# A change to a kernel

A Trainium2 kernel in Tile for eight cores. Each change is traced through the code before it is run; then its result is given, and at the end why.

## The inputs

From the reference program:

~~~python
D_MODEL = 1024
BATCH = 1
SEQ = 256
DEPTH = 2
CONV_DIM = 512
CONV_WIDTH = 31
SB_HEADS = 8
SB_HEAD_DIM = 64
SB_DIM = SB_HEADS * SB_HEAD_DIM
SB_BLOCK = 128
GLA_HEADS = 4
GLA_DK = 128
GLA_DV = 128
GLA_KDIM = GLA_HEADS * GLA_DK
GLA_VDIM = GLA_HEADS * GLA_DV
GLA_GATE_RANK = 16
GLA_GATE_TAU = 16.0
GLA_CHUNK = 64
N_BRANCH = 3
IN_SIZES = (2 * CONV_DIM, 3 * SB_DIM, GLA_KDIM, GLA_KDIM, GLA_VDIM, GLA_VDIM, GLA_GATE_RANK, N_BRANCH * D_MODEL)
IN_COLS = 2 * CONV_DIM + 3 * SB_DIM + 2 * GLA_KDIM + 2 * GLA_VDIM + GLA_GATE_RANK + N_BRANCH * D_MODEL
D_FF = 2816
N_EXPERTS = 8
TOP_K = 2
D_FF_EXPERT = 3584
N_ADA = 6
EPS = 1e-6
kernel_name = 'hybrid_gated_conv_stickbreak_gla_moe'
_drawn_inputs = setup_float32
def setup_float32(seed: int = 0) -> dict:
    key = jax.random.key(0)
    ks = iter(jax.random.split(key, 40))
    def nrm(shape, scale):
        return jax.random.normal(next(ks), shape, jnp.float32) * scale
    def gain(shape):
        return 1.0 + nrm(shape, 0.02)
    L = DEPTH
    ND = (DEPTH + 1) // 2
    NM = DEPTH // 2
    return {
        'x': nrm((BATCH, SEQ, D_MODEL), 1.0),
        'c': nrm((BATCH, D_MODEL), 1.0),
        'ada_w': nrm((L, D_MODEL, N_ADA * D_MODEL), 0.5 * D_MODEL ** -0.5),
        'ada_b': nrm((L, N_ADA * D_MODEL), 0.02),
        'mix_pre_g': gain((L, D_MODEL)),
        'mix_post_g': gain((L, D_MODEL)),
        'ffn_pre_g': gain((L, D_MODEL)),
        'ffn_post_g': gain((L, D_MODEL)),
        'w_in': nrm((L, D_MODEL, IN_COLS), D_MODEL ** -0.5),
        'gla_a2': nrm((L, GLA_GATE_RANK, GLA_KDIM), GLA_GATE_RANK ** -0.5),
        'gla_a_b': nrm((L, GLA_KDIM), 0.02),
        'conv_dw': nrm((L, CONV_WIDTH, CONV_DIM), CONV_WIDTH ** -0.5),
        'conv_dw_b': nrm((L, CONV_DIM), 0.02),
        'conv_ln_g': gain((L, CONV_DIM)),
        'conv_ln_b': nrm((L, CONV_DIM), 0.02),
        'gla_norm_g': gain((L, GLA_VDIM)),
        'w_conv_out': nrm((L, CONV_DIM, D_MODEL), CONV_DIM ** -0.5),
        'w_sb_out': nrm((L, SB_DIM, D_MODEL), SB_DIM ** -0.5),
        'w_gla_out': nrm((L, GLA_VDIM, D_MODEL), GLA_VDIM ** -0.5),
        'w_o': nrm((L, D_MODEL, D_MODEL), D_MODEL ** -0.5),
        'ffn_w_gate': nrm((ND, D_MODEL, D_FF), D_MODEL ** -0.5),
        'ffn_w_up': nrm((ND, D_MODEL, D_FF), D_MODEL ** -0.5),
        'ffn_w_down': nrm((ND, D_FF, D_MODEL), D_FF ** -0.5),
        'router_w': nrm((NM, D_MODEL, N_EXPERTS), D_MODEL ** -0.5),
        'moe_w_gate': nrm((NM, N_EXPERTS, D_MODEL, D_FF_EXPERT), D_MODEL ** -0.5),
        'moe_w_up': nrm((NM, N_EXPERTS, D_MODEL, D_FF_EXPERT), D_MODEL ** -0.5),
        'moe_w_down': nrm((NM, N_EXPERTS, D_FF_EXPERT, D_MODEL), D_FF_EXPERT ** -0.5),
    }
def setup_float32(seed=0):
    import zlib
    import numpy as np
    out = dict(_drawn_inputs(seed))
    spreads = {}
    factors = {'mix_post_g': 2.83,
     'ffn_post_g': 4.062,
     'gla_a_b': 8.0,
     'conv_dw_b': 4.358,
     'conv_ln_g': 3.386,
     'gla_norm_g': 8.0}
    for name, (base, spread) in spreads.items():
        noise = np.random.default_rng([zlib.crc32(name.encode()), seed]).standard_normal(out[name].shape)
        drawn = base * np.exp(spread * noise) if base else spread * noise
        out[name] = __import__('jax').numpy.asarray(drawn.astype(out[name].dtype))
    for name, factor in factors.items():
        out[name] = (out[name] * factor).astype(out[name].dtype)
    return out
def setup_inputs():
    return {k: jnp.asarray(v).astype(jnp.bfloat16) for k, v in setup_float32(0).items()}
~~~

## The kernel

This version passes the check below. Parts that the changes do not touch are left out, as marked.

~~~python
from concourse import mybir
import concourse.bass as bass
F32 = mybir.dt.float32
BF = mybir.dt.bfloat16
H16 = mybir.dt.float16
AF = mybir.ActivationFunctionType
OP = mybir.AluOpType
AXL = mybir.AxisListType
AX = ("core_a", "core_b", "hbm")
HD = ("core_a", "core_b")
G8 = [list(range(8))]
EPS = 1e-6
def input_shard_spec():
    return {
        "ada_w": (None, None, AX),
        "ada_b": (None, AX),
        "gla_a2": (None, None, HD),
        "gla_a_b": (None, HD),
        "conv_dw": (None, None, AX),
        "conv_dw_b": (None, AX),
        "conv_ln_g": (None, AX),
        "conv_ln_b": (None, AX),
# ... lines 23 to 34 left out
def bc_mid(ap, n):
    p, f = ap.shape
    return ap.unsqueeze(1).broadcast_to([p, n, f])
def bc_last(ap, n):
    p, f = ap.shape
    return ap.unsqueeze(2).broadcast_to([p, f, n])
def kernel(tc, ins, outs):
    nc = tc.nc
    V, A, P, PE = nc.vector, nc.scalar, nc.gpsimd, nc.tensor
# ... lines 44 to 52 left out
    wk = wk_cm.__enter__()
    def ps(name, dt=F32, w=512):
        return psp.tile([128, w], dt, name=name, tag="bank")
    def dyn(w, base, width, stride):
        return w[:, bass.ds(pid * stride + base, width)].rearrange("(k p) f -> p k f", p=128)
    phase = [None, []]
    dep = mybir.DependencyInfo(mybir.DependencyClass.NoSync, mybir.DependencyReason.DATA)
    def after(r, *qs):
        for q in qs:
            tc.add_manual_dep(r.ins, q.ins.name, dep, reason="order")
        return r
    def busy(n, r):
        pw = ps("warm")
        for _ in range(n):
            r = after(PE.matmul(pw[:, 0:256], lhsT=idh[:], rhs=iof[:].rearrange("p a s -> p (a s)"), start=True, stop=True), r)
        return r
    def ACT(o, i, f, **kw):
        r = A.activation(o, i, f, **kw)
        if f in (AF.Exp, AF.Ln, AF.Tanh) and phase[0] is not None:
            tc.add_manual_dep(r.ins, phase[0].ins.name, dep, reason="table phase")
            phase[1].append(r)
        return r
    def set_phase(nm):
        p = A.preload_act_table_set(nm)
        for r in phase[1]:
            tc.add_manual_dep(p.ins, r.ins.name, dep, reason="table phase")
        phase[0], phase[1] = p, []
    def sigmoid(o, x):
        V.tensor_scalar_max(o, x, -80.0)
        ACT(o, o, AF.Exp, scale=-1.0)
        ACT(o, o, AF.Ln, bias=1.0)
        ACT(o, o, AF.Exp, scale=-1.0)
    def sig_mul(o, e, x):
        V.tensor_scalar_add(e, e, 1.0)
        V.reciprocal(e, e)
        V.tensor_tensor(o, x, e, OP.mult)
    def rsqrt(o, i, eps, scale=1.0):
        ACT(o, i, AF.Ln, bias=eps, scale=scale)
        ACT(o, o, AF.Exp, scale=-0.5)
    set_phase("natural_log_exp_and_others")
    zer = cst.tile([128, 128], H16, name="zer")
    V.memset(zer[:], 0.0)
    epst = cst.tile([128, 3], F32, name="epst")
    for i, v in enumerate((EPS, 1024 * EPS, 128 * EPS)):
        V.memset(epst[:, i:i + 1], v)
    onesf = cst.tile([128, 128], F32, name="onesf")
    V.memset(onesf[:], 1.0)
    negones = wk.tile([128, 128], F32, name="negones", tag="t1k", bufs=14)
    V.memset(negones[:], -1.0)
    idf = cst.tile([128, 128], F32, name="idf")
    P.affine_select(out=idf[:], in_=onesf[:], pattern=[[-1, 128]], compare_op=OP.is_equal, fill=0.0, base=0, channel_multiplier=1)
    idb = cst.tile([128, 128], BF, name="idb")
    V.tensor_copy(idb[:], idf[:])
    idh = cst.tile([128, 128], H16, name="idh")
    consts = [V.tensor_copy(idh[:], idf[:])]
    msk = cst.tile([128, 128], F32, name="msk")
    P.affine_select(out=msk[:], in_=onesf[:], pattern=[[1, 128]], compare_op=OP.is_gt, fill=0.0, base=0, channel_multiplier=-1)
    mneg = cst.tile([128, 128], BF, name="mneg")
    V.tensor_scalar(mneg[:], msk[:], 30000.0, -30000.0, OP.mult, OP.add)
    nu = cst.tile([128, 128], F32, name="nu")
    P.affine_select(out=nu[:], in_=negones[:], pattern=[[-1, 128]], compare_op=OP.is_ge, fill=0.0, base=0, channel_multiplier=1)
    nuh = cst.tile([128, 128], H16, name="nuh")
    consts.append(V.tensor_copy(nuh[:], nu[:]))
    noh = cst.tile([128, 128], H16, name="noh")
    V.memset(noh[:], -1.0)
    mg = cst.tile([128, 128], F32, name="mg")
    P.affine_select(out=mg[:], in_=onesf[:], pattern=[[1, 128]], compare_op=OP.is_ge, fill=0.0, base=0, channel_multiplier=-1)
    P.memset(mg[0:64, 64:128], 0.0)
    mgb = cst.tile([8, 8], BF, name="mgb")
    V.tensor_copy(mgb[:], mg[0:8, 0:8])
    smk = cst.tile([128, 256], F32, name="smk")
    V.memset(smk[:], 1.0)
    V.memset(smk[:].rearrange("p (n c) -> p n c", n=4)[:, :, 0:1], 0.0)
    sel = cst.tile([128, 2], F32, name="sel")
# ... lines 127 to 129 left out
    sel8 = cst.tile([128, 8, 2], F32, name="sel8")
# ... lines 131 to 133 left out
    selt = cst.tile([16, 128], F32, name="selt")
    consts.append(V.tensor_copy(selt[:], pst[0:16, 0:128]))
    ioi = cst.tile([128, 129], mybir.dt.int32, name="ioi")
    P.iota(ioi[:, 0:128], pattern=[[1, 128]], base=1, channel_multiplier=0)
    P.iota(ioi[:, 128:129], pattern=[[0, 1]], base=1, channel_multiplier=1)
    iof = cst.tile([128, 2, 128], H16, name="iof")
    V.tensor_copy(iof[:, 0, :], ioi[:, 0:128])
    V.tensor_scalar_add(iof[:, 1, :], iof[:, 0, :], 128.0)
    iop = cst.tile([128, 4], F32, name="iop")
# ... lines 143 to 145 left out
    onesb = cst.tile([128, 128], BF, name="onesb")
    V.memset(onesb[:], 1.0)
    ub = cst.tile([128, 128], BF, name="ub")
    V.tensor_tensor(ub[:], msk[:], idf[:], OP.add)
    onesh = cst.tile([8, 128], H16, name="onesh")
    V.memset(onesh[:], 1.0)
    rowsA = cst.tile([20, 128], BF, name="rowsA")
    nc.sync.dma_start(out=rowsA[0:8, :], in_=ins["c"].rearrange("o (k p) -> (o k) p", p=128))
    nc.scalar.dma_start(out=rowsA[8:20, :], in_=ins["ada_b"].rearrange("l (k p) -> (l k) p", p=128))
    xt = wk.tile([128, 2, 1024], BF, name="xt", tag="pt")
    for j in range(2):
        nc.sync.dma_start(out=xt[:, j, :], in_=ins["x"][0, 128 * j:128 * j + 128, :])
    xo = wk.tile([32, 1024], BF, name="xo")
    rows = cst.tile([64, 128], BF, name="rows")
    rows2 = cst.tile([72, 128], BF, name="rows2")
# ... lines 161 to 163 left out
    rows3 = cst.tile([2, 128], BF, name="rows3")
    a2b = cst.tile([16, 2, 128], BF, name="a2b")
    P.dma_start(out=rows3[:], in_=ins["gla_a_b"][:, :])
    for i, n in enumerate(["mix_pre_g", "mix_post_g", "ffn_pre_g", "ffn_post_g"]):
        P.dma_start(out=rows[16 * i:16 * i + 16, :], in_=ins[n].rearrange("l (k p) -> (l k) p", p=128))
    P.dma_start(out=a2b[:], in_=ins["gla_a2"].rearrange("l r c -> r l c"))
    rwb = cst.tile([128, 8, 8], BF, name="rwb")
    def small_loads():
        nc.sync.dma_start(out=xo[:], in_=ins["x"][0][bass.ds(pid * 32, 32), :])
# ... lines 173 to 175 left out
    def LD(out, in_):
        r = nc.sync.dma_start(out=out, in_=in_)
        if gate[0] is not None:
            tc.add_manual_dep(r.ins, gate[0].ins.name, sync_dep, reason="load window")
        if phase[0] is not None:
# ... lines 181 to 188 left out
            if i >= 0:
                tc.add_manual_dep(r.ins, flight[i][0].ins.name, sync_dep, reason="few bytes in flight")
            flight.append((r, kb))
        return r
    def block(kind):
        if kind == "a":
            return wp.tile([128, 7168], BF, name="blka", tag="blka", bufs=5)
        return wp.tile([128, 5120], BF, name="blkb", tag="blkb", bufs=4)
    def part(b, o, *dims):
        n = 1
        for q in dims:
            n *= q
        v = b[:, o:o + n]
        if len(dims) == 2:
            return v.rearrange("p (a f) -> p a f", a=dims[0])
        return v.rearrange("p (a c f) -> p a c f", a=dims[0], c=dims[1])
    def load_ada(l):
        adaw[l] = part(block("a"), 0, 8, 768)
        src = ins["ada_w"][l].rearrange("(k p) f -> p k f", p=128)
        for h in range(2):
            LD(adaw[l][:, 4 * h:4 * h + 4, :], src[:, 4 * h:4 * h + 4, :])
    W = [dict(), dict()]
    def load_mixer(l):
# ... lines 212 to 216 left out
        def mk(nm, shape):
            if nm in ("wlr", "wo"):
                return wp.tile(shape, BF, name=nm, tag=nm, bufs=1)
            n = 1
            for q in shape[1:]:
                n *= q
            w = "b" if nm in ("wgt", "wco", "wsg") else "a"
            d["n" + w] += n
            return part(d[w], d["n" + w] - n, *shape[1:])
# ... lines 226 to 229 left out
    def load_mixer_lr(l):
        w, d, mk = ins["w_in"][l], W[l], W[l]["mk"]
        d["lr"] = mk("wlr", [128, 8, 80])
        LD(d["lr"][:, :, 0:64], dyn(w, 4096, 64, 64))
        LD(d["lr"][:, :, 64:80], w[:, 4608:4624].rearrange("(k p) f -> p k f", p=128))
    def load_mixer_k(l):
        w, d, hd, mk = ins["w_in"][l], W[l], pid // 2, W[l]["mk"]
        d["qk"] = mk("wqk", [128, 8, 128])
        LD(d["qk"][:, :, 0:64], dyn(w, 1024, 64, 64))
        LD(d["qk"][:, :, 64:128], dyn(w, 1536, 64, 64))
        d["gk"] = mk("wgk", [128, 8, 128])
        LD(d["gk"][:], w[:, bass.ds(hd * 128 + 3072, 128)].rearrange("(k p) f -> p k f", p=128))
        d["gq"] = mk("wgq", [128, 8, 128])
        LD(d["gq"][:], w[:, bass.ds(hd * 128 + 2560, 128)].rearrange("(k p) f -> p k f", p=128))
    def load_mixer_v(l):
        w, d, hd, mk = ins["w_in"][l], W[l], pid // 2, W[l]["mk"]
        d["v"] = mk("wv", [128, 8, 192])
        LD(d["v"][:, :, 0:64], dyn(w, 2048, 64, 64))
        LD(d["v"][:, :, 64:128], dyn(w, 3584, 64, 64))
        oth = hd * 256 + 64 - pid * 64
        LD(d["v"][:, :, 128:192], w[:, bass.ds(nc.snap(oth + 3584, min_val=3584, max_val=4032), 64)].rearrange("(k p) f -> p k f", p=128))
    def load_gates(l, cs=(0, 1, 2)):
        w, d = ins["w_in"][l], W[l]
        if 0 in cs:
            d["gt"] = d["mk"]("wgt", [128, 8, 3, 128])
        for c in cs:
            LD(d["gt"][:, :, c, :], dyn(w, 4624 + 1024 * c, 128, 128))
# ... lines 257 to 272 left out
    def load_ffn(n):
        d = W[0]
        if n == "gate":
            d["fa"] = block("a")
        if n != "down":
            d[n] = part(d["fa"], 2816 * (n == "up"), 8, 352)
            LD(d[n][:], ins["ffn_w_" + n][0].rearrange("(k p) f -> p k f", p=128))
            return
        d["down"] = part(block("b"), 0, 3, 1024)
        wd = ins["ffn_w_down"][0]
        LD(d["down"][:, 0:2, :], wd[0:256].rearrange("(k p) f -> p k f", p=128))
        LD(d["down"][0:96, 2, :], wd[256:352])
    MOE = []
# ... lines 286 to 290 left out
        one = e if isinstance(e, int) else bass.ds(e, 1)
# ... lines 292 to 316 left out
    GU, DN = [None] * 8, [None] * 8
# ... lines 318 to 321 left out
    vec = cst.tile([128, 84], F32, name="vec")
# ... lines 323 to 327 left out
    ce = cst.tile([128, 8], F32, name="ce")
    ce_i = ACT(ce[:], cT, AF.Exp, scale=-1.0)
    cond = cst.tile([128, 8], F32, name="cond")
    sig_mul(cond[:], ce[:], cT)
    chl = cst.tile([128, 8, 2], H16, name="chl")
    V.tensor_copy(chl[:, :, 0], cond[:])
    chl_i = V.tensor_tensor(chl[:, :, 1], cond[:], chl[:, :, 0], OP.subtract)
    def gather(ev, mine, pattern, kind="repeat"):
        with tc.collective(replica_groups=G8, shared_outs=[ev], sems=1) as cc:
            (r,) = cc.sems
            inc = cc.remote_dma_broadcast_einops(ev, mine, remote_sem=r, **{kind: pattern})
            cc.wait_inc(r, inc, acquire=[ev])
    def gather2(ev, mine, pattern, kind="repeat"):
        with tc.collective(replica_groups=G8, shared_outs=list(ev), sems=len(ev)) as cc:
            inc = [cc.remote_dma_broadcast_einops(e, m, remote_sem=q, **{kind: pattern}) for e, m, q in zip(ev, mine, cc.sems)]
            for e, i, q in zip(ev, inc, cc.sems):
                cc.wait_inc(q, i, acquire=[e])
    class Exchanges:
        def __init__(self, *bufs):
            self.cm = tc.collective(replica_groups=G8, shared_outs=list(bufs), sems=len(bufs))
            self.cc = self.cm.__enter__()
            self.n = 0
        def run(self, ev, mine, pattern, kind="repeat"):
            q = self.cc.sems[self.n:self.n + len(ev)]
            self.n += len(ev)
            inc = [self.cc.remote_dma_broadcast_einops(e, m, remote_sem=s, **{kind: pattern}) for e, m, s in zip(ev, mine, q)]
            for e, i, s in zip(ev, inc, q):
                self.cc.wait_inc(s, i, acquire=[e])
        def close(self):
            self.cm.__exit__(None, None, None)
    a2f = cst.tile([16, 2, 128], F32, name="a2f")
    def late_vectors():
# ... lines 360 to 363 left out
        vec2 = cst.tile([128, 72], F32, name="vec2")
        V.tensor_copy(vec2[:], prt2[:, 0:72])
        hvec2 = cst.tile([128, 72], F32, name="hvec2")
        hv_i.append(V.tensor_scalar_mul(hvec2[:], vec2[:], 0.5))
        gng = cst.tile([128, 2], F32, name="gng")
# ... lines 369 to 374 left out
    MOD = [None, None]
    def mixer_bufs(l):
        ste = wk.tile([16, 256], F32, name="ste", tag="t1k", bufs=14)
        evc = wk.tile([64, 8, 256], H16, name="evc", tag="evc")
        ev = wk.tile([128, 2, 8, 128], H16, name="ev", tag="ev")
        pr = wk.tile([128, 2, 8, 128], H16, name="pr", tag="pr2")
        return (ste, evc, ev, pr), (ste[:], evc[:], ev[:, 0], ev[:, 1], pr[:, 0], pr[:, 1])
    def ada(l, ex, mod):
# ... lines 383 to 390 left out
        m0 = wk.tile([128, 6], F32, name=f"m0_{l}")
# ... lines 392 to 398 left out
    def modulations(l):
# ... lines 400 to 405 left out
        for nm, sc, gi in (("am", 8, 0), ("af", 32, 2)):
            t = cst.tile([128, 8], F32, name=f"{nm}{l}")
            ADA0.append(V.scalar_tensor_tensor(t[:], m[:, sc:sc + 8], 1.0, g(gi), OP.add, OP.mult))
            d[nm] = t[:]
            t2 = cst.tile([128, 8], F32, name=f"{nm}x{l}")
            later += [ADA0[-1], V.tensor_scalar_mul(t2[:], t[:], 32.0)]
            d[nm + "32"] = t2[:]
        for nm, sc, gi in (("gm", 16, 1), ("gf", 40, 3)):
            t = cst.tile([128, 8], F32, name=f"{nm}{l}")
# ... lines 415 to 418 left out
    DG = []
    def build_dg(l):
        dg = cst.tile([128, 31, 128], BF, name="dg", tag="dg")
        for j in range(0, 31, 4):
            n = min(4, 31 - j)
            (V if l == 0 and j >= 20 else P).tensor_tensor(dg[:, j:j + n, :], bc_mid(idf[:], n), bc_last(hvec2[:, 31 * l + j:31 * l + j + n], 128), OP.mult)
        DG.append(dg)
    ss = wk.tile([128, 2], F32, name="ss")
    xq = wk.tile([128, 2, 1024], F32, name="xq", tag="big")
    rs0 = wk.tile([128, 2], F32, name="rs0")
    ACT(xq[:, 0, :], xt[:, 0, :], AF.Square, accum_out=ss[:, 0:1])
    after(V.scalar_tensor_tensor(xq[:, 1, :], xt[:, 1, :], 1.0, xt[:, 1, :], OP.mult, OP.mult, accum_out=ss[:, 1:2]), *consts)
    rsqrt(rs0[:], ss[:], epst[:, 0:1], 1.0 / 1024)
    rsd = wk.tile([128, 2, 128], F32, name="rsd", tag="t1k", bufs=14)
    rhl = wk.tile([128, 2, 2, 128], H16, name="rhl")
# ... lines 434 to 442 left out
    hT = wk.tile([128, 2, 8, 4, 32], H16, name="hT", tag="hT", bufs=2)
    mod0 = cst.tile([128, 8, 6], F32, name="mod0")
    bufs, aps = mixer_bufs(0)
    mod1 = cst.tile([128, 8, 6], F32, name="mod1")
# ... lines 447 to 450 left out
    X = cst.tile([128, 8, 32], F32, name="X")
# ... lines 452 to 465 left out
    for k in range(8):
        o = hT[:, k // 4, :, k % 4, :]
        i = pxs[k // 2][:, 256 * (k % 2):256 * (k % 2) + 256].rearrange("p (r t) -> p r t", r=8)
        if k >= 4:
            ACT(o, i, AF.Identity, scale=MOD[0]["am"][:, k:k + 1], bias=MOD[0]["shm"][:, k:k + 1])
        else:
            r = V.tensor_scalar(o, i, MOD[0]["am"][:, k:k + 1], MOD[0]["shm"][:, k:k + 1], OP.mult, OP.add)
    for q in mod_i:
        after(q, r)
    def sub_norm(y, gp, a32, sh, l, nm):
        v = wk.tile([128, 4, 8, 32], F32, name="nv", tag="big")
        sr = wk.tile([128, 5, 32], F32, name="sr", tag="sr")
        def fold(c, i, q):
            return V.reduce_sum(sr[:, c], v[:, i, q].rearrange("p k t -> p t k"), axis=AXL.X)
        def total(dst, a, b):
            return PE.matmul(dst[:, 0:32 * (b - a)], lhsT=onesf[:], rhs=sr[:, a:b].rearrange("p i t -> p (i t)"), start=True, stop=True)
        r = P.tensor_tensor(v[:, 3], X[:], X[:], OP.mult)
        if nm != "f0":
            tc.add_manual_dep(r.ins, hc_i[0].ins.name, dep, reason="behind the rows")
        X2 = wk.tile([128, 8, 32], F32, name="X2", tag="X2")
        P.tensor_scalar_mul(X2[:], X[:], 2.0)
        Xa = wk.tile([128, 8, 32], F32, name="Xa", tag="Xa")
# ... lines 488 to 491 left out
        sX = wk.tile([128, 32], F32, name="sX", tag="sX")
        A.copy(sX[:], pX[:, 0:32])
        yg = wk.tile([128, 8, 32], F32, name="yg", tag="t1", bufs=2)
# ... lines 495 to 497 left out
        for i, yp in enumerate(y):
            q = slice(n * i, n * i + n)
            ACT(v[:, 0, q], yp, AF.Square)
            V.tensor_tensor(yg[:, q], yp, bc_last(gp[:, q], 32), OP.mult)
            ACT(v[:, 1, q], yg[:, q], AF.Square)
            r = V.tensor_tensor(v[:, 2, q], X2[:, q], yg[:, q], OP.mult)
            f = fold(i, 0, q)
# ... lines 505 to 512 left out
        rs = wk.tile([128, 32], F32, name="rs", tag="rs", bufs=2)
        rq = wk.tile([128, 32], F32, name="rq", tag="rq")
        xa = wk.tile([128, 8, 32], F32, name="xa", tag="t1", bufs=2)
        P.tensor_tensor(xa[:], yg[:], bc_last(a32, 32), OP.mult)
        lg = wk.tile([128, 32], F32, name="lg", tag="lg")
        ACT(lg[:], pn[:, 0:32], AF.Ln, bias=epst[:, 1:2])
        ACT(rs[:], lg[:], AF.Exp, scale=-0.5)
        ACT(rq[:], lg[:], AF.Exp, scale=-1.0)
        s2 = wk.tile([128, 32], F32, name="s2", tag="rs2", bufs=2)
        s3 = wk.tile([128, 32], F32, name="s3", tag="rs3", bufs=2)
# ... lines 523 to 527 left out
        rs2 = wk.tile([128, 32], F32, name="rs2", tag="rs", bufs=2)
# ... lines 529 to 533 left out
        ho = cst.tile([128, 256], H16, name="ho", tag="ho", bufs=2)
# ... lines 535 to 540 left out
        h32 = cst.tile([128, 8, 32], F32, name="h32", tag="h32")
        V.tensor_tensor(h32[:], xa[:], bc_last(sh, 32), OP.add)
        return h32, ho
    def gather_h(hp, ex, hh):
        ho = hp[1]
        ex.run([hh[:, i].rearrange("p r k t -> p r (k t)") for i in range(2)], [ho[:, 128 * i:128 * i + 128] for i in range(2)], "R p f -> S p R f")
        return hh
    def mixer(l, hT, ex, bufs, during=None):
        ste, evc, ev, pr = bufs
        d = W[l]
        def proj(name, wt, M):
            pt = ps(name)
            pv = pt[0:M, 0:256].rearrange("p (r t) -> p r t", r=8)
            for k in range(8):
                lastmm[0] = PE.matmul(pv, lhsT=wt[:, k, :], rhs=hT[:, k // 4, :, k % 4, :], start=(k == 0), stop=(k == 7))
            return pt
        def wt(nm, shape, dt=F32, bufs=1):
            n = 1
            for q in shape[1:]:
                n *= q
            sh = {"hc": "pt"}.get(nm)
            if sh:
                return wk.tile(shape, dt, name=nm, tag=sh)
            if dt == F32 and n <= 256:
                return wk.tile(shape, dt, name=nm, tag="t1k", bufs=14)
            return wk.tile(shape, dt, name=nm, tag=nm, bufs=bufs)
# ... lines 567 to 574 left out
        tl = wt("tl", [64, 256])
        ACT(tl[:], plr[0:64, 0:256], AF.Tanh, scale=0.5)
        pag = proj(f"pag{l}", d["ag"], 128)
        tg = wt("tg", [64, 256])
        ACT(tg[:], pag[64:128, 0:256], AF.Tanh, scale=0.5)
        set_phase("natural_log_exp_and_others")
        Y = wt("Y", [128, 158], H16)
# ... lines 582 to 590 left out
        ACT(gab[:], pa[:, 0:256], AF.Abs, bias=gb)
        ACT(gab[:], gab[:], AF.Exp, scale=-1.0)
        ACT(gab[:], gab[:], AF.Ln, bias=1.0)
        V.tensor_tensor(gs[:], gs[:], gab[:], OP.subtract)
        b16 = wt("b16", [128, 256])
        V.tensor_tensor_scan(b16[:], smk[:], gs[:], 0.0, OP.mult, OP.add)
        ebp = wt("ebp", [128, 256])
        ebp_i = ACT(ebp[:], b16[:], AF.Exp, scale=1.0 / 16)
        ebn = wt("ebn", [128, 256])
        ACT(ebn[:], b16[:], AF.Exp, scale=-1.0 / 16)
        pqk = proj(f"pqk{l}", d["qk"], 128)
        qT = wt("qT", [64, 256], H16)
# ... lines 603 to 610 left out
        c1 = wk.tile([128, 2, 128], F32, name="c1", tag="c1")
        cb = vec2[:, 62 + l:63 + l]
        ACT(c1[:, 0, :], pc[:, 0:128], AF.Identity, bias=cb)
        c1_i = ACT(c1[:, 1, :], pc[:, 0:128], AF.Square, bias=cb)
        after(ebp_i, c1_i)
        pz = ps(f"pz{l}")
        def zz(dst, stop):
            PE.matmul(dst[:, 0:256], lhsT=kT[:, 0:128], rhs=qT[:], start=True, stop=stop)
# ... lines 619 to 640 left out
        after(ACT(za[:], pz[:, 0:384], AF.Abs), c1_i)
        ACT(za[:], za[:], AF.Exp, scale=-1.0)
        ACT(za[:], za[:], AF.Ln, bias=1.0)
        pgq = proj(f"pgq{l}", d["gq"], 128)
# ... lines 645 to 681 left out
        msq = wt("msq", [128, 128])
        ACT(msq[:], pb[:, 0:128], AF.Square, scale=1.0 / 512)
        V.scalar_tensor_tensor(msq[:], pb[:, 128:256], 1.0 / 512, msq[:], OP.mult, OP.subtract)
        V.tensor_scalar_max(msq[:], msq[:], 0.0)
        after(ACT(msq[:], msq[:], AF.Ln, bias=epst[:, 0:1]), vs_i)
        ACT(msq[:], msq[:], AF.Exp, scale=-0.5)
        V.scalar_tensor_tensor(dd[:], dd[:], vec2[:, 64 + l:65 + l], msq[:], OP.mult, OP.mult)
        le = wt("le", [128, 128])
        le_i = V.tensor_scalar(le[:], dd[:], vec2[:, 66 + l:67 + l], -80.0, OP.add, OP.max)
        ACT(le[:], le[:], AF.Exp, scale=-1.0)
        ACT(le[:], le[:], AF.Ln, bias=1.0)
        ACT(le[:], le[:], AF.Exp, scale=-1.0)
        pga = ps(f"pga{l}")
        pgb = ps(f"pgb{l}")
        def gate_mm(a, b, behind=None):
            for i in range(a, b):
                c, k = i // 8, i % 8
                pv = (pga, pga, pgb)[c][:, 256 * (c % 2):256 * (c % 2) + 256].rearrange("p (r t) -> p r t", r=8)
                r = PE.matmul(pv, lhsT=d["gt"][:, k, c, :], rhs=hT[:, k // 4, :, k % 4, :], start=(k == 0), stop=(k == 7))
                if behind is not None:
                    after(r, behind)
            return r
        gate_mm(0, 4)
        S = []
# ... lines 706 to 747 left out
        for j in range(2):
            cs = slice(128 * j, 128 * j + 128)
            ACT(osq[:, cs], po[j][:, 0:128], AF.Square)
            pon_i = PE.matmul(pon[j], lhsT=onesf[:, 0:64], rhs=osq[:, cs], start=True, stop=True)
            V.scalar_tensor_tensor(ot[:, cs], po[j][0:64, 0:128], gng[0:64, l:l + 1], sgg[:, cs], OP.mult, OP.mult)
# ... lines 753 to 765 left out
        eg = wt("eg", [128, 512])
        ACT(eg[:], pga[:], AF.Tanh, scale=0.5)
        eg2 = wt("eg2", [128, 256])
        ACT(eg2[:], pgb[:, 0:256], AF.Tanh, scale=0.5)
        eg3 = [eg[:, 0:256], eg[:, 256:512], eg2[:]]
        set_phase("natural_log_exp_and_others")
# ... lines 772 to 781 left out
        for h in range(2):
            cs = slice(128 * h, 128 * h + 128)
            for r in range(8):
                fl = dict(start=(r == 0), stop=(r == 7))
                PE.matmul(pyb[h][:, 0:128], lhsT=d["sg"][0:64, r, :], rhs=ev[0:64, h, r, :], **fl)
                r_ = PE.matmul(pyg[h][:, 0:128], lhsT=d["sg"][64:128, r, :], rhs=ev[64:128, h, r, :], **fl)
            V.scalar_tensor_tensor(mb[:, cs], eg3[1][:, cs], 1.0, pyb[h][:, 0:128], OP.add, OP.mult)
            V.scalar_tensor_tensor(mc[:, cs], eg3[2][:, cs], 1.0, pyg[h][:, 0:128], OP.add, OP.mult)
            V.tensor_add(mb[:, cs], mb[:, cs], ma[:, cs])
            late[0] = V.tensor_add(m16[:, cs], mb[:, cs], mc[:, cs])
        busy(6, r_)
        banks = [ps(f"py{l}{b}") for b in range(4)]
        for m in range(8):
            lastmm[0] = PE.matmul(banks[m // 2][:, 256 * (m % 2):256 * (m % 2) + 256], lhsT=d["o"][:, 128 * m:128 * m + 128], rhs=m16[:], start=True, stop=True)
        pt = wk.tile([128, 8, 8, 32], H16, name="pt", tag="pt", bufs=1)
        evac(pt, banks)
        if l == 0:
            load_ffn("up")
            load_ffn("down")
            load_mixer_lr(1)
            load_outs(1, (1,))
        else:
            load_gu(3, qs=(2, 3))
            load_dn(2, (0,))
            load_dn(3)
            load_gu(4, qs=(0,))
        y = exchange(pt, f"mix{l}", ex, pr, during)
        ex.close()
        return y
    def evac(pt, banks):
        for b in range(4):
            src = banks[b][:].rearrange("p (m s t) -> p s m t", m=2, s=8)
            if b % 2 == 0:
                A.mul(pt[:, :, 2 * b:2 * b + 2, :], src, 0.5)
            elif b == 1:
                V.tensor_scalar_mul(pt[:, :, 2 * b:2 * b + 2, :], src, 0.5)
            else:
                gate[0] = A.mul(pt[:, :, 2 * b:2 * b + 2, :], src, 0.5)
    def exchange(pt, nm, ex, pr, during=None):
        last = lastmm[0]
        ex.run([pr[:, i] for i in range(2)], [pt[:, :, 4 * i:4 * i + 4, :].rearrange("p s k t -> p s (k t)") for i in range(2)], "R p S f -> S p R f", kind="rearrange")
        acc = [ps(f"acc_{nm}{i}") for i in range(2)]
        if during is not None:
            during()
        for _ in range(10 if during is None else 4):
            PE.matmul(acc[0][:, 0:256], lhsT=idh[:], rhs=pt[:, 7], start=True, stop=True)
        for i in range(2):
            for r in range(8):
                lastmm[0] = PE.matmul(acc[i][:, 0:128], lhsT=idh[:], rhs=pr[:, i, r, :], start=(r == 0), stop=(r == 7))
        lastmm[0] = last
        return [a[:, 0:128].rearrange("p (k t) -> p k t", k=4) for a in acc]
    def ffn(hT, ex, pr):
        d = W[0]
        set_phase("exp_and_others")
        act = wk.tile([128, 3, 256], H16, name="act", tag="hs", bufs=2)
        for i, M in enumerate((128, 128, 96)):
            pg, pu = ps(f"fg{i}"), ps(f"fu{i}")
            for pt, wn in ((pg, "gate"), (pu, "up")):
                pv = pt[0:M, 0:256].rearrange("p (r t) -> p r t", r=8)
                for k in range(8):
                    lastmm[0] = PE.matmul(pv, lhsT=d[wn][:, k, 128 * i:128 * i + M], rhs=hT[:, k // 4, :, k % 4, :], start=(k == 0), stop=(k == 7))
            if i == 0:
                load_mixer_k(1)
                load_mixer_v(1)
                load_gates(1, (0, 1))
            e = wk.tile([128, 256], F32, name="fe", tag="th", bufs=2)
            ACT(e[0:M], pg[0:M, 0:256], AF.Tanh, scale=0.5)
            V.scalar_tensor_tensor(e[0:M], e[0:M], 1.0, pg[0:M, 0:256], OP.add, OP.mult)
            late[0] = V.tensor_tensor(act[0:M, i, :], e[0:M], pu[0:M, 0:256], OP.mult)
        banks = [ps(f"fd{b}") for b in range(4)]
        for m in range(8):
            dst = banks[m // 2][:, 256 * (m % 2):256 * (m % 2) + 256]
            for i, M in enumerate((128, 128, 96)):
                lastmm[0] = PE.matmul(dst, lhsT=d["down"][0:M, i, 128 * m:128 * m + 128], rhs=act[0:M, i, :], start=(i == 0), stop=(i == 2))
        pt = wk.tile([128, 8, 8, 32], H16, name="pt", tag="pt", bufs=1)
        evac(pt, banks)
        modulations(1)
        set_phase("natural_log_exp_and_others")
        load_gates(1, (2,))
        load_gu(0)
        return exchange(pt, "ffn", ex, pr)
    def route(hl, ho, idle):
        hv = ho[:].rearrange("p (k t) -> p k t", k=8)
        pl = ps("pl")
        for k in range(8):
            PE.matmul(pl[0:32, 0:8], lhsT=hv[:, k, :], rhs=rwb[:, k, :], start=(k == 0), stop=False)
        for k in range(8):
            r = PE.matmul(pl[0:32, 0:8], lhsT=hl[:, k, :], rhs=rwb[:, k, :], start=False, stop=(k == 7))
        idle(r)
        mx = wk.tile([32, 8], F32, name="mx")
        V.max(mx[:], pl[0:32, 0:8])
        nm1 = wk.tile([32, 1], F32, name="nm1")
        V.tensor_scalar_mul(nm1[:], mx[:, 0:1], -1.0)
        ex = wk.tile([32, 8], F32, name="ex")
        ACT(ex[:], pl[0:32, 0:8], AF.Exp, bias=nm1[:])
        cmb = wk.tile([32, 8], F32, name="cmb")
        den = wk.tile([32, 1], F32, name="den")
        gate[0] = V.scalar_tensor_tensor(cmb[:], pl[0:32, 0:8], mx[:, 1:2], ex[:], OP.is_ge, OP.mult, accum_out=den[:])
        V.reciprocal(den[:], den[:])
        V.tensor_scalar(cmb[:], cmb[:], den[:], None, OP.mult)
        pct = ps("pct")
        r = PE.transpose(pct[0:8, 0:32], cmb[:], idf[0:32, 0:32])
        busy(4, r)
        ct = wk.tile([8, 32], F32, name="ct")
        ct_i = V.tensor_copy(ct[:], pct[0:8, 0:32])
        return ct, ct_i
    def token_rows(ho, nm, tag):
        hr = wk.tile([32, 1024], H16, name=nm, tag=tag, bufs=1 + (tag == "th"))
        pr_ = [ps(f"{nm}_ps{i}", H16, 1024) for i in range(2)]
        for k in range(8):
            PE.transpose(pr_[k // 4][0:32, 128 * (k % 4):128 * (k % 4) + 128], ho[:, 32 * k:32 * k + 32], idh[:])
        A.copy(hr[:, 0:512], pr_[0][0:32, 0:512])
        (V.tensor_copy if tag == "th" else A.copy)(hr[:, 512:1024], pr_[1][0:32, 0:512])
        return hr
    def moe(h32, ho):
        ET = mybir.EngineType
        INR = "counts are clamped to 1..128, and the offsets are sums of counts of 512 places"
        I32 = mybir.dt.int32
        ys = wk.tile([128, 8, 640], H16, name="ys", tag="ys")
        P.memset(ys[:], 0.0)
        acts = [wk.tile([128, 4, 128], BF, name=f"mact{i}") for i in range(3)]
        for a in acts:
            V.memset(a[64:128, 3, :], 0.0)
        hl = wk.tile([128, 8, 32], H16, name="hl")
        V.tensor_tensor(hl[:], h32[:], ho[:].rearrange("p (k t) -> p k t", k=8), OP.subtract)
        hr = token_rows(ho, "hr", "th")
        htok = wk.tile([128, 2, 1024], H16, name="htok", tag="hT", bufs=2)
        call = wk.tile([8, 8, 32], F32, name="call")
        pgs = [ps(f"mpg{i}") for i in range(2)]
        pus = [ps(f"mpu{i}") for i in range(2)]
        def zero(r, *ts):
            for t in ts:
                for h in range(2):
                    after(PE.matmul(t[:, 256 * h:256 * h + 256], lhsT=zer[:], rhs=iof[:].rearrange("p a s -> p (a s)"), start=True, stop=True), r)
        ct, ct_i = route(hl, ho, lambda r: zero(r, *pgs, *pus))
        with tc.collective(replica_groups=G8, shared_outs=[htok[:], call[:]], sems=2) as cc:
            inc = 0
            for j in range(2):
                inc += cc.remote_dma_broadcast_einops(htok[:, j, :], hr[16 * j:16 * j + 16, :], remote_sem=cc.sems[0], repeat="R p f -> S (R p) f")
            inc1 = cc.remote_dma_broadcast_einops(call[:], ct[:], remote_sem=cc.sems[1], repeat="R p f -> S p R f")
            cc.wait_inc(cc.sems[1], inc1, acquire=[call[:]])
            cc.wait_inc(cc.sems[0], inc, acquire=[htok[:]])
        def behind(r):
            tc.add_manual_dep(r.ins, ct_i.ins.name, dep, reason="behind the routing")
        sm = ps("small")
        xh = wk.tile([128, 256], H16, name="xh")
        behind(V.tensor_copy(xh[:], X[:].rearrange("p k t -> p (k t)")))
        xr_ = token_rows(xh, "xr", "xr")
        gow = wk.tile([128, 1], F32, name="gow")
        behind(V.tensor_scalar_mul(gow[:], MOD[1]["gf"][:, bass.ds(pid, 1)], 1.0 / 32))
        nhalf = wk.tile([128, 2], F32, name="nhalf")
        P.memset(nhalf[:], -0.5)
        gdi = wk.tile([128, 128], F32, name="gdi", tag="th", bufs=2)
        V.tensor_scalar(gdi[:], idf[:], gow[:], None, OP.mult)
        pgp = ps("pgp")
        PE.matmul(pgp[:, 0:128], lhsT=onesf[:], rhs=gdi[:], start=True, stop=True)
        gpr = wk.tile([128, 128], F32, name="gpr")
        A.copy(gpr[:], pgp[:, 0:128])
        set_phase("exp_and_others")
        budget[0] = 7.0
        gate[0] = ct_i
        load_gu(4, qs=(1, 2, 3))
        load_gu(5, wk.tile([128, 7168], BF, name="gu5", tag="gu5"))
        phs = [sm, ps("mph1")]
        pds = [ps(f"mpd{i}") for i in range(2)]
        cnt_ps = pds[1][0:1, 264:272]
        def warm(n):
            for _ in range(n):
                PE.matmul(pds[0][:, 0:256], lhsT=idh[:], rhs=iof[:].rearrange("p a s -> p (a s)"), start=True, stop=True)
        jrq = lambda t: t.rearrange("e r (j q) -> e j r q", j=2)
        mk4 = wk.tile([8, 2, 8, 16], BF, name="mk_")
        mk_ = mk4[:].rearrange("e j r q -> e (j r q)")
        V.tensor_single_scalar(mk4[:], jrq(call[:]), 0.0, op=OP.is_gt)
        for j in range(2):
            PE.matmul(sm[:, 8 * j:8 * j + 8], lhsT=mk_[:, 128 * j:128 * j + 128], rhs=idb[0:8, 0:8], start=True, stop=True)
        warm(2)
        mT = wk.tile([128, 2, 8], BF, name="mT")
        V.tensor_copy(mT[:].rearrange("p j e -> p (j e)"), sm[:, 0:16])
        PE.matmul(sm[:, 16:24], lhsT=ub[:], rhs=mT[:, 0], start=True, stop=True)
        PE.matmul(sm[:, 24:32], lhsT=onesb[:], rhs=mT[:, 0], start=True, stop=False)
        PE.matmul(sm[:, 24:32], lhsT=ub[:], rhs=mT[:, 1], start=False, stop=True)
        for j in range(2):
            PE.matmul(cnt_ps, lhsT=onesb[:, 0:1], rhs=mT[:, j], start=(j == 0), stop=(j == 1))
        warm(4)
        posT = wk.tile([128, 16], F32, name="posT")
        V.tensor_tensor(posT[:], sm[:, 16:32], mT[:].rearrange("p j e -> p (j e)"), OP.mult)
        G = wk.tile([128, 2, 8, 128], BF, name="G")
        ints = wk.tile([1, 25], I32, name="ints")
        ints_i = [None]
        def make_G(e, b):
            for j in range(2):
                r = V.tensor_scalar(G[:, j, e, :], iof[:, b, :], posT[:, 8 * j + e:8 * j + e + 1], None, OP.is_equal)
                if e:
                    tc.add_manual_dep(r.ins, ints_i[0].ins.name, dep, reason="behind the counts")
            return r
        G_i = make_G(0, 0)
        after(V.tensor_scalar(ints[:, 16:24], cnt_ps, 128.0, 1.0, OP.min, OP.max), G_i)
        nr = wk.tile([1, 2, 16], F32, name="nr")
        V.tensor_scalar_min(nr[:, 0, 0:8], cnt_ps, 128.0)
        V.tensor_scalar(nr[:, 0, 8:16], cnt_ps, -128.0, 0.0, OP.add, OP.max)
        V.tensor_tensor_scan(nr[:, 1], onesf[0:1, 0:16], nr[:, 0], 0.0, OP.mult, OP.add)
        V.tensor_tensor(ints[:, 0:16], nr[:, 1], nr[:, 0], OP.subtract)
        ints_i[0] = V.tensor_tensor(ints[:, 24:25], nr[:, 1, 15:16], nr[:, 1, 7:8], OP.subtract)
        r4 = wk.tile([8, 4, 256], H16, name="r4")
        Sc = wk.tile([128, 4, 256], H16, name="Sc")
        bc = wk.tile([128, 2, 512], H16, name="bc")
        shp = [None] * 8
        def mm(out, lhsT, rhs, e, dyn_, **kw):
            if not dyn_:
                return PE.matmul(out, lhsT=lhsT, rhs=rhs, **kw)
            reg, mv_ = shp[e]
            r = PE.matmul(out.shape_from_register(reg), lhsT=lhsT, rhs=rhs.shape_from_register(reg), **kw)
            tc.add_manual_dep(r.ins, mv_.ins.name, dep, reason="token count of the expert")
            return r
        def pick(e, phs, dyn_):
            hs = wk.tile([128, 8, 128], BF, name="hs", tag="hs", bufs=2)
            for h in range(2):
                ph = phs[h]
                for k in range(4):
                    for j in range(2):
                        c0 = 512 * h + 128 * k
                        lastmm[0] = mm(ph[:, 128 * k:128 * k + 128], htok[:, j, c0:c0 + 128], G[:, j, e, :], e, dyn_, start=(j == 0), stop=(j == 1))
                dst = hs[:, 4 * h:4 * h + 4, :].rearrange("p k s -> p (k s)")
                A.copy(dst, ph[:])
            return hs
        act_i = [None]
        def gate_up(e, gu, hs, pg, pu, dyn_):
            for c in range(7):
                dst = pg[:, 128 * c:128 * c + 128] if c < 4 else pu[:, 128 * c - 512:128 * c - 384]
                for k in range(8):
                    mm(dst, gu[:, k, 128 * c:128 * c + 128], hs[:, k, :], e, dyn_, start=(k == 0), stop=(k == 7))
            th = wk.tile([128, 512], F32, name="th", tag="th", bufs=2)
            ACT(th[:], pg[:], AF.Tanh, scale=0.5)
            V.scalar_tensor_tensor(th[:], th[:], 1.0, pg[:], OP.add, OP.mult)
            act = acts[2 if e == 7 else e % 2]
            V.tensor_tensor(act[0:64, 0, :], th[0:64, 0:128], pg[64:128, 384:512], OP.mult)
            V.tensor_tensor(act[64:128, 0:3, :].rearrange("p i s -> p (i s)"), th[64:128, 0:384], pu[0:64, 0:384], OP.mult)
            act_i[0] = V.tensor_tensor(act[0:64, 1:4, :].rearrange("p i s -> p (i s)"), th[0:64, 128:512], pu[64:128, 0:384], OP.mult)
            return act
        def down(e, dn, act, pds, off, dyn_):
            for h in range(2):
                pd = pds[h]
                for m in range(4):
                    c0 = 512 * h + 128 * m
                    for i in range(4):
                        lastmm[0] = mm(pd[:, 128 * m:128 * m + 128], dn[:, i, c0:c0 + 128], act[:, i, :], e, dyn_, start=(i == 0), stop=(i == 3))
                dst = ys[:, 4 * h:4 * h + 4, bass.ds(off, 128)]
                src = pd[:].rearrange("p (m s) -> p m s", m=4)
                if h and e < 5:
                    V.tensor_copy(dst, src)
                else:
                    A.copy(dst, src)
        hs = pick(0, phs, False)
        zero(lastmm[0], *pds)
        _, cnt = nc.values_load_multi_w_load_instructions(ints[:, 16:24], engines=[ET.PE], min_val=1, max_val=128, skip_runtime_bounds_check_because=INR)
        one = PE.to_reg(1)
        for e in range(0, 8, 4):
            regs = [PE.shape_register(e + i) for i in range(4)]
            mv_ = PE.move_shape(regs, [[(one, cnt[e + i]), (one, one), (one, one), (one, one)] for i in range(4)])
            for i in range(4):
                shp[e + i] = (regs[i], mv_)
        prev = off = None
        for e in range(8):
            if e < 7:
                make_G(e + 1, 0)
                hs2 = pick(e + 1, phs, True)
            act = gate_up(e, GU[e], hs, pgs[e % 2], pus[e % 2], True)
            hs = hs2
            if e < 2:
                budget[0] = 30.0
                load_dn(e + 4)
                load_gu(e + 6)
            if e == 0:
                cum = wk.tile([8, 256], F32, name="cum")
                after(V.tensor_tensor_scan(cum[:], onesf[0:8, 0:1].broadcast_to([8, 256]), mk_, 0.0, OP.mult, OP.add), ints_i[0])
                nn = wk.tile([8, 2], F32, name="nn")
                V.tensor_scalar_min(nn[:, 0:1], cum[:, 255:256], 128.0)
                V.tensor_scalar(nn[:, 1:2], cum[:, 255:256], -128.0, 0.0, OP.add, OP.max)
            if e == 1:
                _, off = nc.values_load_multi_w_load_instructions(ints[:, 0:8], engines=[ET.Activation, ET.DVE], min_val=0, max_val=512, skip_runtime_bounds_check_because=INR)
            if e == 2:
                prk, pof = pgs[1][0:8, 0:256], pus[1][0:8, 256:259]
                PE.matmul(prk, lhsT=mgb[:], rhs=mk_, start=True, stop=True)
                PE.matmul(pof[:, 0:2], lhsT=msk[0:8, 0:8], rhs=nn[:], start=True, stop=True)
                PE.matmul(pof[:, 2:3], lhsT=onesf[0:8, 0:8], rhs=nn[:, 0:1], start=True, stop=True)
                rk = wk.tile([8, 256], F32, name="rk")
                A.copy(rk[:], prk)
                ofs = wk.tile([8, 4], F32, name="ofs")
                V.tensor_copy(ofs[:, 0:3], pof)
                V.tensor_tensor(ofs[:, 1:2], ofs[:, 1:2], ofs[:, 2:3], OP.add)
                P.tensor_tensor(ofs[:, 3:4], ofs[:, 1:2], ofs[:, 0:1], OP.subtract)
                P.tensor_scalar_add(ofs[:, 3:4], ofs[:, 3:4], -128.0)
                gs_ = wk.tile([8, 256], F32, name="gs_")
                P.tensor_scalar(gs_[:], cum[:], 128.0, ofs[:, 3:4], OP.is_gt, OP.mult)
                P.tensor_scalar_add(gs_[:], gs_[:], ofs[:, 0:1])
                P.tensor_tensor(gs_[:], gs_[:], cum[:], OP.add)
                for c in range(2):
                    mc = wk.tile([8, 256], F32, name="mc_", tag="mc_", bufs=2)
                    P.tensor_single_scalar(mc[:], rk[:], float(c + 1), op=OP.is_equal)
                    P.tensor_tensor(mc[:], mc[:], mk_, OP.mult)
                    P.tensor_tensor(r4[:, c, :], mc[:], gs_[:], OP.mult)
                    v4 = lambda t: t.rearrange("e (j r q) -> e j r q", j=2, r=8)
                    P.tensor_tensor(v4(r4[:, 2 + c, :]), v4(mc[:]), jrq(call[:]), OP.mult)
            if e == 7:
                down(5, DN[5], acts[1], pds, off[5], True)
            if prev is not None and e != 6:
                down(e - 1, DN[e - 1], prev, pds, off[e - 1], True)
                if e in (3, 4):
                    load_dn(e + 3)
            if e == 4:
                for c in range(4):
                    dst = (pgs if c < 2 else pus)[1]
                    after(PE.matmul(dst[:, 256 * (c % 2):256 * (c % 2) + 256], lhsT=onesh[:], rhs=r4[:, c, :], start=True, stop=True), lastmm[0])
                for c in range(2):
                    A.copy(bc[:, c, :], (pgs, pus)[c][1][:])
            for b in {4: (0,), 5: (1, 2), 6: (3,)}.get(e, ()):
                s2_ = wk.tile([128, 256], H16, name="s2_", bufs=2)
                after(V.scalar_tensor_tensor(Sc[:, b, :], bc[:, 0, 0:256], iop[:, b:b + 1], bc[:, 1, 0:256], OP.is_equal, OP.mult), act_i[0])
                after(V.scalar_tensor_tensor(s2_[:], bc[:, 0, 256:512], iop[:, b:b + 1], bc[:, 1, 256:512], OP.is_equal, OP.mult), act_i[0])
                P.tensor_tensor(Sc[:, b, :], Sc[:, b, :], s2_[:], OP.add)
            prev = act
        down(7, DN[7], prev, phs, off[7], True)
        over = nc.values_load(ints[:, 24:25], min_val=0, max_val=256)
        ph = phase[0]
        phase[0] = gate[0] = None
        with tc.If(over > 0):
            with tc.For_i(0, 8) as ei:
                _, off1 = nc.values_load_multi_w_load_instructions(ints[:, bass.ds(ei + 8, 1)], engines=[ET.Activation, ET.DVE], min_val=0, max_val=512, skip_runtime_bounds_check_because=INR)
                gu, dn = load_gu(ei), load_dn(ei)
                for j in range(2):
                    V.tensor_scalar(G[:, j, 0, :], iof[:, 1, :], posT[:, bass.ds(ei + 8 * j, 1)], None, OP.is_equal)
                hs = pick(0, [ps("oh0"), ps("oh1")], False)
                act = gate_up(0, gu, hs, ps("og"), ps("ou"), False)
                down(0, dn, act, [ps("od0"), ps("od1")], off1[0], False)
        phase[0] = ph
        recv = wk.tile([128, 4, 8, 128], H16, name="recv", tag="gu5")
        pyt = [ps("pyt0"), ps("pyt1")]
        yt = wk.tile([128, 4, 128], H16, name="yt")
        pyo = [ps("pyo0"), ps("pyo1")]
        xrow = wk.tile([128, 2, 1024], H16, name="xrow", tag="hT", bufs=2)
        with tc.collective(replica_groups=G8, shared_outs=[recv[:, i] for i in range(4)] + [xrow[:]], sems=5) as cc:
            inc = [cc.remote_dma_broadcast_einops(recv[:, i], ys[:, :, 128 * i:128 * i + 128], remote_sem=cc.sems[i], rearrange="R p S f -> S p R f") for i in range(4)]
            incx = sum(cc.remote_dma_broadcast_einops(xrow[:, j, :], xr_[16 * j:16 * j + 16, :], remote_sem=cc.sems[4], repeat="R p f -> S (R p) f") for j in range(2))
            for i in range(4):
                cc.wait_inc(cc.sems[i], inc[i], acquire=[recv[:, i]])
            cc.wait_inc(cc.sems[4], incx, acquire=[xrow[:]])
        busy(12, lastmm[0])
        for b in range(4):
            for r in range(8):
                PE.matmul(pyt[b % 2][:, 0:128], lhsT=recv[:, b, r, :], rhs=idh[:], start=(r == 0), stop=(r == 7))
            A.mul(yt[:, b, :], pyt[b % 2][:, 0:128], 0.5)
        for b in range(4):
            for j in range(2):
                PE.matmul(pyo[j][:, 0:128], lhsT=Sc[:, b, 128 * j:128 * j + 128], rhs=yt[:, b, :], start=(b == 0), stop=(b == 3))
        mine = wk.tile([128, 2, 64], F32, name="mine")
        msum = wk.tile([128, 2], F32, name="msum")
        junk = wk.tile([128, 2, 128], F32, name="junk", tag="th", bufs=2)
        fe = wk.tile([128, 2, 8, 64], F32, name="fe_", tag="ys")
        fs = wk.tile([128, 9, 2], F32, name="fs")
        P.memset(fs[:, 8, :], EPS)
        ex = Exchanges(fs[:, 0:8, :], fe[:, 0], fe[:, 1])
        s2 = wk.tile([128, 2], F32, name="ls2")
        fo = wk.tile([128, 2, 8, 128], BF, name="fo")
        ov_ = out[0].rearrange("(r j q) f -> j r q f", r=8, j=2)
        xv = xrow[:].rearrange("p j (r f) -> p j r f", r=8)
        for j in range(2):
            sq_ = A.activation(junk[:, j], pyo[j][:, 0:128], AF.Square, scale=1.0 / 32, accum_out=msum[:, j:j + 1])
            V.tensor_tensor(mine[:, j].bitcast(H16), pyo[j][:, 0:128], gpr[:], OP.mult)
        set_phase("natural_log_exp_and_others")
        after(phase[0], sq_)
        ex.run([fs[:, 0:8, :], fe[:, 0], fe[:, 1]], [msum[:], mine[:, 0], mine[:, 1]], "R p f -> S p R f")
        ex.close()
        V.reduce_sum(s2[:], fs[:].rearrange("p r c -> p c r"), axis=AXL.X)
        ACT(s2[:], s2[:], AF.Ln)
        ACT(s2[:], s2[:], AF.Exp, scale=-0.5)
        for j in range(2):
            fv = fe[:, j].bitcast(H16)
            fo1 = wk.tile([128, 8, 128], H16, name="fo1", tag="hs", bufs=2)
            n = 4 - j
            A.mul(fo1[:, 4:8], fv[:, 4:8], s2[:, j:j + 1])
            if j:
                P.tensor_scalar_mul(fo1[:, 3:4], fv[:, 3:4], s2[:, j:j + 1])
            st_ = V.scalar_tensor_tensor(fo[:, j, 0:n], fv[:, 0:n], s2[:, j:j + 1], xv[:, j, 0:n], OP.mult, OP.add)
            if j:
                after(st_, tt_)
            tt_ = V.tensor_tensor(fo[:, j, n:8], fo1[:, n:8], xv[:, j, n:8], OP.add)
            nc.sync.dma_start(out=ov_[j], in_=fo[:, j].rearrange("p r f -> p (r f)"))
    y = mixer(0, hT, ex, bufs, lambda: ada(1, ex, mod1))
    build_dg(1)
    h1 = wk.tile([128, 2, 8, 4, 32], H16, name="hT", tag="hT", bufs=2)
    h2 = wk.tile([128, 2, 8, 4, 32], H16, name="hT", tag="hT", bufs=2)
    pr = wk.tile([128, 2, 8, 128], H16, name="pr", tag="pr2")
    flat = lambda t: t.rearrange("p r k t -> p r (k t)")
    ex = Exchanges(flat(h1[:, 0]), flat(h1[:, 1]), pr[:, 0], pr[:, 1], flat(h2[:, 0]), flat(h2[:, 1]))
    h32 = sub_norm(y, MOD[0]["gm"], MOD[0]["af32"], MOD[0]["shf"], 0, "m0")
    gather_h(h32, ex, h1)
    acc = ffn(h1, ex, pr)
    h32 = sub_norm(acc, MOD[0]["gf"], MOD[1]["am32"], MOD[1]["shm"], 1, "f0")
    gather_h(h32, ex, h2)
    ex.close()
    bufs, aps = mixer_bufs(1)
    ex = Exchanges(*aps)
    y = mixer(1, h2, ex, bufs)
    h32 = sub_norm(y, MOD[1]["gm"], MOD[1]["af32"], MOD[1]["shf"], 1, "m1")
    wk_cm.__exit__(None, None, None)
    mo_cm = tc.sbuf_pool(name="mo", bufs=1, reuse_waits="tile")
    wk = mo_cm.__enter__()
    moe(*h32)
    for cm in (mo_cm, wp_cm, ps_cm, cst_cm):
        cm.__exit__(None, None, None)
~~~

## The check

Each version is built for the chip and then run in the instruction-level simulator with its race detector on. The run must end, and the outputs must be finite and agree with the reference within bounds. A version can fail by a data race, a semaphore race, a deadlock, NaN or inf, wrong values, a read of memory that it has not written, or a refusal by the build. The simulator fills memory that was never written with NaN and refuses most reads of bytes that still belong to an earlier tile. Tile gives a tile its slot at its first write; tiles of one tag take their slots in the order in which the code first writes them, while other ready work may be reordered; a deadlock over slots is found when the kernel is built.

## Change 1, to the kernel above

~~~diff
--- before.py
+++ after.py
@@ -929,8 +929,6 @@
         xr_ = token_rows(xh, "xr", "xr")
         gow = wk.tile([128, 1], F32, name="gow")
         behind(V.tensor_scalar_mul(gow[:], MOD[1]["gf"][:, bass.ds(pid, 1)], 1.0 / 32))
-        nhalf = wk.tile([128, 2], F32, name="nhalf")
-        P.memset(nhalf[:], -0.5)
         gdi = wk.tile([128, 128], F32, name="gdi", tag="th", bufs=2)
         V.tensor_scalar(gdi[:], idf[:], gow[:], None, OP.mult)
         pgp = ps("pgp")
@@ -1144,8 +1142,9 @@
         fo = wk.tile([128, 2, 8, 128], BF, name="fo")
         ov_ = out[0].rearrange("(r j q) f -> j r q f", r=8, j=2)
         xv = xrow[:].rearrange("p j (r f) -> p j r f", r=8)
+        sq_ = A.activation(junk[:, 1], pyo[1][:, 0:128], AF.Square, scale=1.0 / 32, accum_out=msum[:, 1:2])
+        V.scalar_tensor_tensor(junk[:, 0], pyo[0][:, 0:128], 1.0 / 1024, pyo[0][:, 0:128], OP.mult, OP.mult, accum_out=msum[:, 0:1])
         for j in range(2):
-            sq_ = A.activation(junk[:, j], pyo[j][:, 0:128], AF.Square, scale=1.0 / 32, accum_out=msum[:, j:j + 1])
             V.tensor_tensor(mine[:, j].bitcast(H16), pyo[j][:, 0:128], gpr[:], OP.mult)
         set_phase("natural_log_exp_and_others")
         after(phase[0], sq_)
~~~

### Trace

1. The diff, in order.
 - Hunk 1 removes `nhalf` (SBUF tile [128, 2] F32, own tag, 8 bytes per partition) and its `P.memset(nhalf[:], -0.5)`.
 - Hunk 2 takes the `A.activation` Square out of the j loop and keeps it for j=1 only: it reads `pyo[1][:, 0:128]`, writes `junk[:, 1]` and `msum[:, 1:2]`.
 - Hunk 2 adds one `V.scalar_tensor_tensor` for j=0: output `junk[:, 0]`, inputs `pyo[0][:, 0:128]` twice, constant 1.0/1024, accumulator output `msum[:, 0:1]`.
 - The loop keeps only the two `V.tensor_tensor` products into `mine`. No semaphore and no exchange shape changes.

2. Does anything still read `nhalf`? It is local to `moe`, whose printed body is whole; the name occurs only in the two removed lines. No `after` or manual dependency names that memset, so no wait goes with it. SBUF use only falls. Closed.

3. Is `msum` fully written before it is sent? `msum` is [128, 2]. Column 1 is written by ScalarE's accumulator and column 0 by VectorE's, both before `ex.run([fs[:, 0:8, :], ...], [msum[:], mine[:, 0], mine[:, 1]], ...)` in program order. Tile tracks both writers, so the sending DMA waits on both. The columns are disjoint.

4. Names: `sq_` is used in `after(phase[0], sq_)`. It was the j=1 Square before, and it is the only Square now, so the table load still sits behind the last activation of the old phase. `tt_` is set at j=0 and first read at j=1, unchanged. Closed by those lines.

5. Can PSUM banks collide? Each `ps` call takes its own [128, 512] F32 slot, 2 KiB, one bank. `pyo[0]` and `pyo[1]` are two tiles, so ScalarE reads one bank while VectorE reads the other. The products then read `pyo[0]` and `pyo[1]` on VectorE; the j=1 product against the ScalarE Square is a same-bank pair, which Tile serializes. The last writers are the b=3 matmuls with `stop=(b == 3)`; both readers depend on them.

6. Slots: `junk` has tag "th" with `bufs=2`, shape [128, 2, 128] F32, 1 KiB. Its first writer is now the Square into `junk[:, 1]`, or the VectorE write, but it still follows the earlier "th" tiles of `gate_up`. Nothing reads `junk`. No slot cycle arises: the last `th` readers are the products in `gate_up`, long before the result exchange.

7. Arithmetic: the Square computes (x/32)^2 = x^2/1024. The new form computes (x * 1/1024) * x, the same in fp32. The sum over 128 columns goes to `msum[:, 0:1]`. The same form with `accum_out` stands earlier: `V.scalar_tensor_tensor(xq[:, 1, :], xt[:, 1, :], 1.0, xt[:, 1, :], OP.mult, OP.mult, accum_out=ss[:, 1:2])`. There `xt` lies in SBUF.

8. Are the operands of the new instruction legal? `pyo = [ps("pyo0"), ps("pyo1")]` come from the PSUM pool, and `pyo[0][:, 0:128]` is given as in0 and as in1. The constant is an immediate, so both streams are full tensor inputs from PSUM. The Trainium skill's PSUM page allows a VectorE instruction at most one tensor input from PSUM; given two, the chip reads the second as zeros and reports no error. The exemptions are pointer scalars and the match-value pairs; neither applies. That both inputs name the same bytes is not among the exemptions.

9. How do the neighbours look? `V.scalar_tensor_tensor(th[:], th[:], 1.0, pg[:], ...)` has one PSUM tensor. `V.scalar_tensor_tensor(msq[:], pb[:, 128:256], 1.0 / 512, msq[:], ...)` has one. `V.tensor_tensor(mine[:, j]..., pyo[j]..., gpr[:], ...)` has one, since `gpr` was copied to SBUF. The new line is the one with two.

10. What follows if it is built and run with the chip's rule? The product is x/1024 * 0 = 0, so `msum[:, 0:1]` is 0 on every core. `fs` sums to EPS = 1e-6 for j=0, `s2` becomes 1e-6 ** -0.5 = 1000, and half the rows are scaled far too large: finite but wrong. If the build checks the operand rule, it stops earlier.

11. Weighing: steps 2 to 7 close. The one fault is step 8, an operand pair the hardware rules do not allow, present on every schedule. A refusal at build would be met before any value. The skill's words on the missing error are about the chip, and whether the builder checks this is not printed; wrong values are the next candidate, and a pass remains if neither builder nor simulator enforces it. The forecast is a refusal by the build.

Verdict before the run: the build refuses it (chance of passing: 17 in 100).

### Result

The version was refused by the build.

~~~text
AssertionError: scalar_tensor_tensor: in0 and in1 cannot both be in PSUM; an instruction reads at most one non-scalar input from PSUM (copy one to SBUF first)
~~~

## Trying a fix

Step 8 found this fault: the assertion's `in0` and `in1` are both `pyo[0][:, 0:128]` in the added `scalar_tensor_tensor`, where one PSUM input is allowed. One factor must come from SBUF; `junk[:, 0]`, already the output, can hold the copy, so VectorE keeps the j=0 square.

~~~diff
--- before.py
+++ after.py
@@ -1144,5 +1144,6 @@
         xv = xrow[:].rearrange("p j (r f) -> p j r f", r=8)
         sq_ = A.activation(junk[:, 1], pyo[1][:, 0:128], AF.Square, scale=1.0 / 32, accum_out=msum[:, 1:2])
-        V.scalar_tensor_tensor(junk[:, 0], pyo[0][:, 0:128], 1.0 / 1024, pyo[0][:, 0:128], OP.mult, OP.mult, accum_out=msum[:, 0:1])
+        V.tensor_copy(junk[:, 0], pyo[0][:, 0:128])
+        V.scalar_tensor_tensor(junk[:, 0], junk[:, 0], 1.0 / 1024, pyo[0][:, 0:128], OP.mult, OP.mult, accum_out=msum[:, 0:1])
         for j in range(2):
             V.tensor_tensor(mine[:, j].bitcast(H16), pyo[j][:, 0:128], gpr[:], OP.mult)
~~~

The copy reads one PSUM tensor and the square reads one more beside SBUF `junk[:, 0]`, so the assertion holds. Both values are the same F32 data, and the accumulator still receives the sum of x^2/1024. Tile tracks the write before the in-place read, a form `th` already uses in `gate_up`. No tile or byte is added. The remaining risk is a later fault hidden by the build refusal; a pass is likely. Chance of passing: 90 in 100.

The patched version passed the check.

The pass confirms that the copy into `junk[:, 0]` satisfies the operand rule and that the outputs agree with the reference within the check's bounds; the patched version was not run on a chip. The patch cures the fault: `pyo[0]` is now one input and the other lies in SBUF. It keeps the j=0 square on VectorE and costs one extra VectorE instruction. Giving `junk[:, 0]` as both inputs would also meet the rule.

## Why change 1 failed

The deciding rule, in the assertion and on the Trainium skill's PSUM page alike, limits a VectorE instruction to one tensor input from PSUM, and it is applied before any schedule or semaphore matters. Before the change, `A.activation(junk[:, j], pyo[j][:, 0:128], AF.Square, ...)` kept to one PSUM input: ScalarE read the tensor once and squared it itself.

On a chip. The build refuses this version, so no program exists and nothing reaches a chip.

The trace in hindsight. The forecast was right. Step 8 decided it, and step 9's comparison with neighbours that have a single PSUM input holds.

Step 10 is conditional and was not run. Step 11 left open whether the builder checks the operands; the result settles that it does. The patched version's pass bears out step 7's arithmetic, with one factor taken from an SBUF copy, and shows no second fault behind the refusal.

To carry over. When a square-and-sum moves from a ScalarE activation to a two-input VectorE instruction, check which memory each tensor input lies in: the same PSUM tile given as in0 and in1 counts as two PSUM inputs.
